# Attention scan buffers and the low key operand in the stick-breaking attention of the first block

A Trainium2 kernel in raw Bass, reviewed for correctness before it was run.

## The reference

~~~python
import math
import jax, jax.numpy as jnp
from jax import lax
import numpy as np
D_MODEL = 1024
BATCH = 1
SEQ = 1024
DEPTH = 1
PLE_DIM = 256
D_POOL = D_MODEL // 2
POOL_WINDOWS = (2, 4, 8, 16)
N_POOL_GROUPS = len(POOL_WINDOWS)
POOL_GROUP_DIM = D_POOL // N_POOL_GROUPS
SB_HEADS = 8
SB_HEAD_DIM = 64
D_SB = SB_HEADS * SB_HEAD_DIM
Q_BLOCK = 128
D_FF = ((8 * D_MODEL // 3 + 255) // 256) * 256
D_IN = D_POOL + 3 * D_SB + 2 * D_MODEL
RMS_EPS = 1e-6
def rms_norm(x, gain):
    xf = x.astype(jnp.float32)
    inv = lax.rsqrt(jnp.mean(xf * xf, axis=-1, keepdims=True) + RMS_EPS)
    return (xf * inv * gain.astype(jnp.float32)).astype(x.dtype)
def pool_mixer(u, w_pool, pool_scale):
    B, S, _ = u.shape
    uf = u.astype(jnp.float32)
    csum = jnp.cumsum(uf, axis=1)
    t = jnp.arange(S, dtype=jnp.int32)
    outs = []
    for g, w in enumerate(POOL_WINDOWS):
        sl = slice(g * POOL_GROUP_DIM, (g + 1) * POOL_GROUP_DIM)
        cg = csum[..., sl]
        prev = jnp.pad(cg, ((0, 0), (w, 0), (0, 0)))[:, :S]
        count = jnp.minimum(t + 1, w).astype(jnp.float32)[None, :, None]
        outs.append((cg - prev) / count - uf[..., sl])
    pooled = jnp.stack(outs, axis=2).astype(u.dtype)
    mixed = jnp.einsum('bsgc,gcd->bsgd', pooled, w_pool).reshape(B, S, D_POOL)
    return mixed * pool_scale
def stick_breaking_attention(q, k, v):
    B, H, S, dh = q.shape
    n_blk = S // Q_BLOCK
    scale = 1.0 / math.sqrt(dh)
    q_blocks = q.reshape(B, H, n_blk, Q_BLOCK, dh).transpose(2, 0, 1, 3, 4)
    starts = jnp.arange(n_blk, dtype=jnp.int32) * Q_BLOCK
    k_pos = jnp.arange(S, dtype=jnp.int32)
    def one_block(args):
        q_i, start = args
        z = jnp.einsum('bhqd,bhkd->bhqk', q_i, k).astype(jnp.float32) * scale
        t_pos = start + jnp.arange(Q_BLOCK, dtype=jnp.int32)
        mask = k_pos[None, :] < t_pos[:, None]
        log_fail = jnp.where(mask, jax.nn.log_sigmoid(-z), 0.0)
        suffix = lax.cumsum(log_fail, axis=3, reverse=True) - log_fail
        a = jnp.where(mask, jnp.exp(jax.nn.log_sigmoid(z) + suffix), 0.0)
        return jnp.einsum('bhqk,bhkd->bhqd', a.astype(v.dtype), v)
    out = lax.map(one_block, (q_blocks, starts))
    return out.transpose(1, 2, 0, 3, 4).reshape(B, H, S, dh)
def first_inputs(seed: int = 0) -> dict:
    key = jax.random.key(seed)
    ks = jax.random.split(key, 20)
    f32 = jnp.float32
    def nrm(k, shape, fan_in):
        return jax.random.normal(k, shape, f32) * (fan_in ** -0.5)
    def gain(k, shape):
        return jnp.ones(shape, f32) + 0.02 * jax.random.normal(k, shape, f32)
    return {
        "x": jax.random.normal(ks[0], (BATCH, SEQ, D_MODEL), f32),
        "p": jax.random.normal(ks[1], (DEPTH, BATCH, SEQ, PLE_DIM), f32),
        "norm_mix": gain(ks[2], (DEPTH, D_MODEL)),
        "w_in": nrm(ks[3], (DEPTH, D_MODEL, D_IN), D_MODEL),
        "w_pool": nrm(ks[4], (DEPTH, N_POOL_GROUPS, POOL_GROUP_DIM, POOL_GROUP_DIM), POOL_GROUP_DIM),
        "pool_scale": gain(ks[5], (DEPTH, D_POOL)),
        "w_branch_a": nrm(ks[6], (DEPTH, D_POOL, D_MODEL), D_POOL),
        "w_branch_b": nrm(ks[7], (DEPTH, D_SB, D_MODEL), D_SB),
        "w_out": nrm(ks[8], (DEPTH, D_MODEL, D_MODEL), D_MODEL),
        "norm_ffn": gain(ks[9], (DEPTH, D_MODEL)),
        "w_ffn_gate": nrm(ks[10], (DEPTH, D_MODEL, D_FF), D_MODEL),
        "w_ffn_up": nrm(ks[11], (DEPTH, D_MODEL, D_FF), D_MODEL),
        "w_ffn_down": nrm(ks[12], (DEPTH, D_FF, D_MODEL), D_FF),
        "norm_ple": gain(ks[13], (DEPTH, D_MODEL)),
        "w_ple_gate": nrm(ks[14], (DEPTH, D_MODEL, D_MODEL), D_MODEL),
        "w_ple_proj": nrm(ks[15], (DEPTH, PLE_DIM, D_MODEL), PLE_DIM),
        "norm_final": gain(ks[16], (D_MODEL,)),
    }
def first_block(x, p, norm_mix, w_in, w_pool, pool_scale, w_branch_a, w_branch_b, w_out,
              norm_ffn, w_ffn_gate, w_ffn_up, w_ffn_down, norm_ple, w_ple_gate, w_ple_proj,
              norm_final):
    B, S, _ = x.shape
    split_at = [D_POOL, D_POOL + D_SB, D_POOL + 2 * D_SB, D_POOL + 3 * D_SB,
                D_POOL + 3 * D_SB + D_MODEL]
    for i in range(DEPTH):
        h = rms_norm(x, norm_mix[i])
        proj = h @ w_in[i]
        u_pool, q, k, v, g_a, g_b = jnp.split(proj, split_at, axis=-1)
        y_a = pool_mixer(u_pool, w_pool[i], pool_scale[i])
        to_heads = lambda t: t.reshape(B, S, SB_HEADS, SB_HEAD_DIM).transpose(0, 2, 1, 3)
        y_b = stick_breaking_attention(to_heads(q), to_heads(k), to_heads(v))
        y_b = y_b.transpose(0, 2, 1, 3).reshape(B, S, D_SB)
        merged = (jax.nn.sigmoid(g_a) * (y_a @ w_branch_a[i])
                  + jax.nn.sigmoid(g_b) * (y_b @ w_branch_b[i]))
        x = x + merged @ w_out[i]
        h = rms_norm(x, norm_ffn[i])
        x = x + (jax.nn.silu(h @ w_ffn_gate[i]) * (h @ w_ffn_up[i])) @ w_ffn_down[i]
        gate = jax.nn.sigmoid(rms_norm(x, norm_ple[i]) @ w_ple_gate[i])
        x = x + gate * (p[i] @ w_ple_proj[i])
    return rms_norm(x, norm_final)
ML_H = 4
ML_HD = D_MODEL // 8
ML_W = ML_H * ML_HD
ML_CONV = 4
ML_CHUNK = 64
ATT_H = 8
ATT_KV = 2
ATT_HD = 64
ATT_W = ATT_H * ATT_HD
WINDOW = 128
ATT_BLOCK = WINDOW
ROPE_THETA = 10000.0
MIX_W = ML_W + ATT_W
IN_COLS = 4 * ML_W + 2 * ML_H + ATT_W + 2 * ATT_KV * ATT_HD
D_FF_2 = 2816
FFN_CONV = 3
N_MOD = 6
def rms_norm_2(x, g):
    xf = x.astype(jnp.float32)
    y = xf * lax.rsqrt(jnp.mean(xf * xf, axis=-1, keepdims=True) + RMS_EPS)
    return (y * g.astype(jnp.float32)).astype(x.dtype)
def causal_dwconv(x, w, b):
    k_len, ch = w.shape
    y = lax.conv_general_dilated(
        x, w[:, None, :].astype(x.dtype), window_strides=(1,),
        padding=((k_len - 1, 0),), dimension_numbers=("NWC", "WIO", "NWC"),
        feature_group_count=ch)
    return y + b.astype(x.dtype)
def rope(x, pos):
    half = x.shape[-1] // 2
    inv = ROPE_THETA ** (-jnp.arange(half, dtype=jnp.float32) / half)
    ang = pos.astype(jnp.float32)[:, None] * inv[None, :]
    cos = jnp.cos(ang)[None, :, None, :]
    sin = jnp.sin(ang)[None, :, None, :]
    xf = x.astype(jnp.float32)
    x1, x2 = xf[..., :half], xf[..., half:]
    return jnp.concatenate([x1 * cos - x2 * sin, x2 * cos + x1 * sin], axis=-1)
def sliding_window_attention(q, k, v, sinks):
    B, S, H, D = q.shape
    G = k.shape[2]
    R = H // G
    nb = S // ATT_BLOCK
    qb = q.reshape(B, nb, ATT_BLOCK, G, R, D)
    kb = k.reshape(B, nb, ATT_BLOCK, G, D)
    vb = v.reshape(B, nb, ATT_BLOCK, G, D)
    pad = ((0, 0), (1, 0), (0, 0), (0, 0), (0, 0))
    kband = jnp.concatenate([jnp.pad(kb, pad)[:, :-1], kb], axis=2)
    vband = jnp.concatenate([jnp.pad(vb, pad)[:, :-1], vb], axis=2)
    s = jnp.einsum('bnqgrd,bnkgd->bngrqk', qb, kband) * (1.0 / math.sqrt(D))
    qi = jnp.arange(ATT_BLOCK)[:, None] + ATT_BLOCK
    kj = jnp.arange(2 * ATT_BLOCK)[None, :]
    rel = qi - kj
    band = (rel >= 0) & (rel < WINDOW)
    kpos = jnp.arange(nb)[:, None, None] * ATT_BLOCK + kj[None] - ATT_BLOCK
    valid = band[None] & (kpos >= 0)
    s = jnp.where(valid[None, :, None, None], s, -jnp.inf)
    sk = sinks.astype(jnp.float32).reshape(G, R)[None, None, :, :, None, None]
    m = jnp.maximum(jnp.max(s, axis=-1, keepdims=True), sk)
    p = jnp.exp(s - m)
    denom = jnp.sum(p, axis=-1, keepdims=True) + jnp.exp(sk - m)
    p = p / denom
    o = jnp.einsum('bngrqk,bnkgd->bnqgrd', p, vband)
    return o.reshape(B, S, H, D)
def mlstm_chunkwise(q, k, v, i_pre, logf):
    B, S, H, D = q.shape
    L = ML_CHUNK
    nc = S // L
    to_c = lambda t: t.reshape(B, nc, L, H, D).transpose(1, 0, 3, 2, 4)
    to_cg = lambda t: t.reshape(B, nc, L, H).transpose(1, 0, 3, 2)
    causal = jnp.tril(jnp.ones((L, L), dtype=bool))
    def step(carry, xs):
        C, n, m = carry
        qc, kc, vc, ic, fc = xs
        b = jnp.cumsum(fc, axis=-1)
        dmat = jnp.where(causal, b[..., :, None] - b[..., None, :] + ic[..., None, :], -jnp.inf)
        m_inter = b + m[..., None]
        m_t = jnp.maximum(m_inter, jnp.max(dmat, axis=-1))
        w_inter = jnp.exp(m_inter - m_t)
        sqk = jnp.einsum('bhtd,bhsd->bhts', qc, kc) * jnp.exp(dmat - m_t[..., None])
        num = jnp.einsum('bhts,bhsd->bhtd', sqk, vc) + \
            w_inter[..., None] * jnp.einsum('bhvk,bhtk->bhtv', C, qc)
        den = jnp.sum(sqk, axis=-1) + w_inter * jnp.einsum('bhk,bhtk->bht', n, qc)
        h = num / jnp.maximum(jnp.abs(den), jnp.exp(-m_t))[..., None]
        b_last = b[..., -1]
        g = b_last[..., None] - b + ic
        m_new = jnp.maximum(b_last + m, jnp.max(g, axis=-1))
        decay = jnp.exp(b_last + m - m_new)
        ws = jnp.exp(g - m_new[..., None])
        C_new = decay[..., None, None] * C + jnp.einsum('bhsv,bhsk->bhvk', vc * ws[..., None], kc)
        n_new = decay[..., None] * n + jnp.einsum('bhs,bhsk->bhk', ws, kc)
        return (C_new, n_new, m_new), h
    init = (jnp.zeros((B, H, D, D), jnp.float32), jnp.zeros((B, H, D), jnp.float32),
            jnp.zeros((B, H), jnp.float32))
    _, hs = lax.scan(step, init, (to_c(q), to_c(k), to_c(v), to_cg(i_pre), to_cg(logf)))
    return hs.transpose(1, 0, 3, 2, 4).reshape(B, S, H, D)
def token_mixer(h, w_in, ml_conv_w, ml_conv_b, ml_i_b, ml_f_b, ml_norm_g,
                attn_sinks, attn_norm_g, w_out):
    B, S, _ = h.shape
    proj = h @ w_in
    cuts = [2 * ML_W, 3 * ML_W, 4 * ML_W, 4 * ML_W + 2 * ML_H, 4 * ML_W + 2 * ML_H + ATT_W]
    qk_ml, v_ml, o_ml, gates, q_at, kv_at = jnp.split(proj, cuts, axis=-1)
    qk_ml = jax.nn.silu(causal_dwconv(qk_ml, ml_conv_w, ml_conv_b)).astype(jnp.float32)
    q_ml = qk_ml[..., :ML_W].reshape(B, S, ML_H, ML_HD)
    k_ml = qk_ml[..., ML_W:].reshape(B, S, ML_H, ML_HD) * (1.0 / math.sqrt(ML_HD))
    v_ml = v_ml.astype(jnp.float32).reshape(B, S, ML_H, ML_HD)
    gates = gates.astype(jnp.float32)
    i_pre = gates[..., :ML_H] + ml_i_b.astype(jnp.float32)
    logf = jax.nn.log_sigmoid(gates[..., ML_H:] + ml_f_b.astype(jnp.float32))
    h_ml = mlstm_chunkwise(q_ml, k_ml, v_ml, i_pre, logf)
    h_ml = rms_norm_2(h_ml, ml_norm_g)
    h_ml = h_ml * jax.nn.sigmoid(o_ml.astype(jnp.float32).reshape(B, S, ML_H, ML_HD))
    h_ml = h_ml.reshape(B, S, ML_W).astype(h.dtype)
    pos = jnp.arange(S)
    q_at = rope(q_at.reshape(B, S, ATT_H, ATT_HD), pos)
    k_at = rope(kv_at[..., :ATT_KV * ATT_HD].reshape(B, S, ATT_KV, ATT_HD), pos)
    v_at = kv_at[..., ATT_KV * ATT_HD:].astype(jnp.float32).reshape(B, S, ATT_KV, ATT_HD)
    o_at = sliding_window_attention(q_at, k_at, v_at, attn_sinks).reshape(B, S, ATT_W)
    o_at = rms_norm_2(o_at, attn_norm_g).astype(h.dtype)
    return jnp.concatenate([h_ml, o_at], axis=-1) @ w_out
def conv_ffn(h, w_up, conv_w, conv_b, w_down):
    u = causal_dwconv(h @ w_up, conv_w, conv_b)
    g, val = u[..., :D_FF_2], u[..., D_FF_2:]
    return (jax.nn.gelu(g, approximate=True) * val) @ w_down
def second_inputs(seed: int = 0) -> dict:
    key = jax.random.key(seed)
    ks = jax.random.split(key, 24)
    f32 = jnp.float32
    nrm = lambda k, shp, s: jax.random.normal(k, shp, f32) * s
    gain = lambda k, shp: 1.0 + 0.05 * jax.random.normal(k, shp, f32)
    L = DEPTH
    f_bias = jnp.linspace(3.0, 6.0, ML_H, dtype=f32)[None, :] + nrm(ks[7], (L, ML_H), 0.1)
    return {
        "x": nrm(ks[0], (BATCH, SEQ, D_MODEL), 1.0),
        "c": nrm(ks[1], (BATCH, D_MODEL), 1.0),
        "w_ada": nrm(ks[2], (L, D_MODEL, N_MOD * D_MODEL), 0.5 * D_MODEL ** -0.5),
        "b_ada": nrm(ks[3], (L, N_MOD * D_MODEL), 0.02),
        "pre_mix_g": gain(ks[4], (L, D_MODEL)),
        "w_in": nrm(ks[5], (L, D_MODEL, IN_COLS), D_MODEL ** -0.5),
        "ml_conv_w": nrm(ks[6], (L, ML_CONV, 2 * ML_W), ML_CONV ** -0.5),
        "ml_conv_b": nrm(ks[8], (L, 2 * ML_W), 0.02),
        "ml_i_b": nrm(ks[9], (L, ML_H), 0.1),
        "ml_f_b": f_bias,
        "ml_norm_g": gain(ks[10], (L, ML_H, ML_HD)),
        "attn_sinks": nrm(ks[11], (L, ATT_H), 1.0),
        "attn_norm_g": gain(ks[12], (L, ATT_W)),
        "w_out": nrm(ks[13], (L, MIX_W, D_MODEL), MIX_W ** -0.5),
        "post_mix_g": gain(ks[14], (L, D_MODEL)),
        "pre_ffn_g": gain(ks[15], (L, D_MODEL)),
        "w_up": nrm(ks[16], (L, D_MODEL, 2 * D_FF_2), D_MODEL ** -0.5),
        "ffn_conv_w": nrm(ks[17], (L, FFN_CONV, 2 * D_FF_2), FFN_CONV ** -0.5),
        "ffn_conv_b": nrm(ks[18], (L, 2 * D_FF_2), 0.02),
        "w_down": nrm(ks[19], (L, D_FF_2, D_MODEL), D_FF_2 ** -0.5),
        "post_ffn_g": gain(ks[20], (L, D_MODEL)),
    }
def second_block(x, c, w_ada, b_ada, pre_mix_g, w_in, ml_conv_w, ml_conv_b, ml_i_b,
              ml_f_b, ml_norm_g, attn_sinks, attn_norm_g, w_out, post_mix_g,
              pre_ffn_g, w_up, ffn_conv_w, ffn_conv_b, w_down, post_ffn_g):
    c_act = jax.nn.silu(c)
    for l in range(DEPTH):
        mod = c_act @ w_ada[l] + b_ada[l]
        sh1, sc1, g1, sh2, sc2, g2 = [t[:, None, :] for t in jnp.split(mod, N_MOD, axis=-1)]
        h = rms_norm_2(x, pre_mix_g[l]) * (1.0 + sc1) + sh1
        y = token_mixer(h, w_in[l], ml_conv_w[l], ml_conv_b[l], ml_i_b[l], ml_f_b[l],
                        ml_norm_g[l], attn_sinks[l], attn_norm_g[l], w_out[l])
        x = x + g1 * rms_norm_2(y, post_mix_g[l])
        h = rms_norm_2(x, pre_ffn_g[l]) * (1.0 + sc2) + sh2
        y = conv_ffn(h, w_up[l], ffn_conv_w[l], ffn_conv_b[l], w_down[l])
        x = x + g2 * rms_norm_2(y, post_ffn_g[l])
    return x
def setup_inputs(seed=0):
    out = dict(first_inputs(seed))
    for name, value in second_inputs(seed + 1).items():
        if name != "x":
            out[name + "_2"] = value
    return out
def reference(
    x, p, norm_mix, w_in, w_pool, pool_scale, w_branch_a, w_branch_b, w_out, norm_ffn,
    w_ffn_gate, w_ffn_up, w_ffn_down, norm_ple, w_ple_gate, w_ple_proj, norm_final, c_2,
    w_ada_2, b_ada_2, pre_mix_g_2, w_in_2, ml_conv_w_2, ml_conv_b_2, ml_i_b_2, ml_f_b_2,
    ml_norm_g_2, attn_sinks_2, attn_norm_g_2, w_out_2, post_mix_g_2, pre_ffn_g_2, w_up_2,
    ffn_conv_w_2, ffn_conv_b_2, w_down_2, post_ffn_g_2,
):
    x = first_block(
        x, p, norm_mix, w_in, w_pool, pool_scale, w_branch_a, w_branch_b, w_out, norm_ffn,
        w_ffn_gate, w_ffn_up, w_ffn_down, norm_ple, w_ple_gate, w_ple_proj, norm_final,
    )
    return second_block(
        x, c_2, w_ada_2, b_ada_2, pre_mix_g_2, w_in_2, ml_conv_w_2, ml_conv_b_2, ml_i_b_2,
        ml_f_b_2, ml_norm_g_2, attn_sinks_2, attn_norm_g_2, w_out_2, post_mix_g_2, pre_ffn_g_2,
        w_up_2, ffn_conv_w_2, ffn_conv_b_2, w_down_2, post_ffn_g_2,
    )
_drawn_inputs = setup_inputs
def setup_inputs(seed=0):
    import zlib
    import numpy as np
    out = dict(_drawn_inputs(seed))
    spreads = {}
    factors = {'norm_mix': 4.479,
     'pool_scale': 6.354,
     'norm_ffn': 4.471,
     'norm_ple': 200.0,
     'norm_final': 2.759,
     'pre_mix_g_2': 3.991,
     'ml_conv_b_2': 64.0,
     'ml_i_b_2': 200.0,
     'ml_norm_g_2': 24.983,
     'attn_sinks_2': 51.912,
     'attn_norm_g_2': 15.416,
     'post_mix_g_2': 10.343,
     'pre_ffn_g_2': 2.919,
     'ffn_conv_b_2': 7.697,
     'post_ffn_g_2': 11.192}
    for name, (base, spread) in spreads.items():
        noise = np.random.default_rng([zlib.crc32(name.encode()), seed]).standard_normal(out[name].shape)
        drawn = base * np.exp(spread * noise) if base else spread * noise
        out[name] = __import__('jax').numpy.asarray(drawn.astype(out[name].dtype))
    for name, factor in factors.items():
        out[name] = (out[name] * factor).astype(out[name].dtype)
    return out
~~~

## The kernel before

This version passed the check below.

Parts that the change does not touch are left out, as marked.

~~~python
from contextlib import ExitStack
import numpy as np
import concourse.bass as bass
from concourse import mybir
F32 = mybir.dt.float32
F32R = mybir.dt.float32r
BF16 = mybir.dt.bfloat16
ACT = mybir.ActivationFunctionType
ALU = mybir.AluOpType
AX = mybir.AxisListType
P = 128
T = 1024
D = 1024
KD = D // P
NB = T // P
HALF = 512
NH = T // HALF
EPS = 1e-6
NEG = -1e30
WINDOWS = (2, 4, 8, 16)
D_SB = 512
SB_DIM = 64
D_FF = 2816
KF = D_FF // P
ML_H, ML_D = 4, 128
ML_CONV = 4
AT_H, AT_KV, AT_DIM = 8, 2, 64
FFN_CONV = 3
TAIL = 3
FFN_GROUP = 2
EXACT_FROM = 16.0
VEC = {}
# ... lines 33 to 43 left out
N_VEC = _columns()
CONST = {}
N_CONST = 0
# ... lines 47 to 49 left out
def constants():
# ... lines 51 to 73 left out
    rope = np.concatenate([np.tile(cos, (4, 1)), np.tile(sin, (4, 1))], axis=1)
    return table, masks, late, np.ascontiguousarray(rope)
SHARED = {name: place for place, names in {
    "sigmoids": ("fail", "beta"),
    "weights": ("weight_hi", "y_part", "u_raw"),
    "weight_lows": ("weight_lo", "y"),
# ... lines 80 to 103 left out
class Signals:
# ... lines 105 to 108 left out
    def sem(self, name):
        name = SHARED.get(name, name)
        if name not in self.sems:
            self.sems[name] = self.stack.enter_context(self.nc.semaphore("s_" + name))
# ... lines 113 to 136 left out
class Pairs:
    def __init__(self, mem):
        self.mem, self.n, self.place, self.emptied = mem, 0, {}, [()] * 4
    def take(self, use, emptied):
        i = self.n % 4
        self.n += 1
        self.place[use] = i
        before, self.emptied[i] = self.emptied[i], emptied
        return before
    def begin(self, n, emptied):
        self.n, self.emptied = n, list(emptied)
# ... lines 148 to 152 left out
N_GROUPS = KF // FFN_GROUP
KH = KD // 2
HID_LAST = KF - FFN_GROUP
# ... lines 156 to 162 left out
FF_ORDER = first_ffn_order()
UP_LOW, SUM_2, DIFF_3, SUM_1, UP_HIGH, GATE_HIGH, DIFF_4 = range(7)
PRODUCTS = range(7)
def down_behind(i):
    return i // 2 - 1 if i % 2 == 0 and 2 <= i < HID_LAST else None
PAIR_OF = {"a": "gu", "b": "gu2"}
DOWN_OF = {"a": "w_down", "b": "w_down2"}
SLOTS_OF = {"a": "down", "b": "down2"}
PLAIN = 2
# ... lines 172 to 236 left out
def mixing_chunks():
    chunks = []
    for j in range(4):
        for g, par, before in ((1, 0, False), (1, 0, True), (1, 1, False), (1, 1, True), (0, 0, False), (0, 1, False)):
            for n in range(4 * g, 4 * g + 4):
                chunks.append((j, par, g, before, n, 0, 4) if before else (j, par, g, before, n, 4 * g, n - 4 * g + 1))
    return chunks
CHUNKS = mixing_chunks()
PER_PAIR = len(CHUNKS) // 4
QUADS = [CHUNKS[i][:4] for i in range(0, len(CHUNKS), 4)]
SUMS = [(j, par, g) for j, par, g, before in QUADS if g == 0 or before]
def chunk_where(fits):
    return max(i for i, (j, par, g, before, _, first, _) in enumerate(CHUNKS) if fits(j, par, g, first // 4))
def quad_where(fits):
    return max(q for q, (j, par, g, _) in enumerate(QUADS) if fits(j, par, g))
def sum_of(quad):
    return SUMS.index(QUADS[quad][:3])
MIX_AFTER = 3
def two_blocks(nc, io, known=None):
    with ExitStack() as ctx:
        S = Signals(nc, ctx, known)
# ... lines 258 to 264 left out
        def sb_in(scope, name, shape, dt=F32):
            return scope.enter_context(nc.sbuf_tensor(name, shape, dt))
# ... lines 267 to 272 left out
        mod = sb("mod", [P, 6 * KD])
        gain = sb("gain", [P, 4 * KD])
        final_gain = sb("final_gain", [P, 4, KD])
        eps_col = sb("eps_col", [P, 2])
        w_raw = sb("w_raw", [P, 2, 1024])
        w_hi = sb("w_hi", [P, 2, 1024], F32R)
        w_lo = sb("w_lo", [P, 2, 1024], F32R)
        tmp = sb("tmp_mem", [P, 2, T])
        norm_row = sb("norm_row", [P, T])
        h_hi = sb("h_hi", [P, KD, T], F32R)
        h_lo = sb("h_lo", [P, KD, T], F32R)
        psum = ctx.enter_context(nc.psum_tensor("psum_mem", [P, 8, HALF], F32))
        pairs = Pairs(psum)
        first = ExitStack()
        x_first = sb_in(first, "x_first", [P, KD, T])
        masks = sb_in(first, "masks", [P, P])
        first.close()
        outer = ExitStack()
        raw = ExitStack()
        yb_raw = sb_in(raw, "yb_raw", [P, 4, T])
        attn = ExitStack()
        q_both = [sb_in(attn, f"q_both{par}", [P, T], F32R) for par in range(2)]
        k_twice = [sb_in(attn, f"k_twice{par}", [P, T], F32R) for par in range(2)]
        k_low = sb_in(attn, "k_low", [P, T], F32R)
        v_parts = [sb_in(attn, f"v_parts{i}", [P, NB, 2, P], F32R) for i in range(2)]
        v_raw = sb_in(attn, "v_raw", [P, HALF])
        weight_hi = [sb_in(attn, f"weight_hi{i}", [P, 4, HALF], F32R) for i in range(2)]
        weight_lo = [sb_in(attn, f"weight_lo{i}", [P, 4, HALF], F32R) for i in range(2)]
        beta = [sb_in(attn, f"beta{i}", [P, HALF]) for i in range(4)]
        fail = [sb_in(attn, f"fail{i}", [P, HALF + 1]) for i in range(2)]
        left = [sb_in(attn, f"left{i}", [P, HALF + 1]) for i in range(3)]
        carry = sb_in(attn, "carry", [P, 4])
        attn.close()
        raw.close()
        ya_lo = sb_in(outer, "ya_lo", [P, 4, T], F32R)
        yb_hi = sb_in(outer, "yb_hi", [P, 4, T], F32R)
        yb_lo = sb_in(outer, "yb_lo", [P, 4, T], F32R)
        ya_hi = sb_in(outer, "ya_hi", [P, 4, T], F32R)
        PAD = 16
        pool_scope = ExitStack()
        u_mem = [sb_in(pool_scope, f"u_mem{i}", [P, T + 128])[:, 0:PAD + T] for i in range(3)]
        pl_hi = [sb_in(pool_scope, f"pl_hi{i}", [P, T], F32R) for i in range(2)]
        pl_lo = [sb_in(pool_scope, f"pl_lo{i}", [P, T], F32R) for i in range(2)]
        pool_scope.close()
        merged = sb_in(outer, "merged", [P, KD, T])
        ada_raw = [sb_in(outer, f"ada_raw{i}", [P, HALF]) for i in range(2)] + [merged[:, KD - 1, HALF:T]]
        ada_sum = [sb_in(outer, f"ada_sum{i}", [P, HALF]) for i in range(2)]
        c_silu = sb_in(outer, "c_silu", [P, KD])
        outer.close()
        resident = ExitStack()
        x1 = sb_in(resident, "x_block1", [P, KD, T])
        ff1 = ExitStack()
        form_hi_mem = sb_in(ff1, "form_hi", [P, 3, KH, HALF], F32R)
# ... lines 326 to 347 left out
        CP = ML_CONV - 1
# ... lines 349 to 355 left out
        CHUNK_ROWS = slice(64, 96)
# ... lines 357 to 372 left out
        HG = AT_H // AT_KV
# ... lines 374 to 393 left out
        GATES = 16
        BESIDE = (GATES,) + tuple(range(16))
        def steps_beside(at_step):
            return 3 if at_step < NB else 2
        STEPS_FIRST, STEPS_BETWEEN, STEPS_CHUNK = 4, 8, 4
        OPENED = (2, 2, 5, 5)
        GATED_FROM = OPENED
        CLOCK_VALUES, CLOCK_NORM, CLOCK_CHUNK, CLOCK_END = 5, 38, 8, 11
        EARLY = 5
        MID_POOL = (2, 5, 7)
# ... lines 404 to 415 left out
        BACK_FORMS = (SUM_2, DIFF_3, GATE_HIGH)
# ... lines 417 to 427 left out
        END_BANKS, SUM_BANK, NORM_BANKS, ADDED_BANKS = 4, 4, (5, 0), (6, 7)
        END_POOL = ((5, 6, 7), (5, 6, 7))
        END_ADDED = (6, 4)
# ... lines 431 to 440 left out
        def half_of(n):
            return slice(n * HALF, (n + 1) * HALF)
        def head_rows(par):
            return slice(64 * par, 64 * par + 64)
        def block_of(b):
            return slice(b * P, (b + 1) * P)
        def bank(b):
            return psum[:, b, :]
        carried = {i for i, (_, _, g, before, _, _, _) in enumerate(CHUNKS) if g == 1 and not before}
        N_ADA = 6 * NH
        ADA_AFTER = (4, 5, 3, 2)
        N_RAW = len(ada_raw)
# ... lines 453 to 474 left out
        def two_rows(q, late=0):
            return slice(KH * late + 2 * q, KH * late + 2 * q + 2)
        def back_form(mem, of_h, j, q):
            if j == SUM_1:
# ... lines 479 to 503 left out
        LAST = len(CHUNKS) - 1
        at_end = {
            "first": [("inv", ("a", 1, "square")), ("inv_v", ("a", 1)), ("sum", ("a", 1)), ("row_v", ("a", 5))],
            "attn": [("y", len(SUMS) - 1), ("weight_lo", LAST), ("mixed", len(QUADS) - 1)],
        }
        def tensor(e):
# ... lines 510 to 518 left out
            def keep_clock(out, n):
                for _ in range(n):
                    e.matmul(out[:, 0:P], const("ones"), const("ident"), start=True, stop=True, skip_group_check=True)
            def project(use, n, rhs, emptied, blocks=range(KD), beside=0, row_read=None):
                for event in pairs.take(use, emptied):
                    w.wait_ge(*event)
                keep_clock(pairs.half(use, 0), beside)
                i = n % 2
                for at, b in enumerate(blocks):
                    high, low = w_hi[:, i, block_of(b)], w_lo[:, i, block_of(b)]
                    x_high, x_low, events = rhs[at]
# ... lines 530 to 542 left out
                unit_end[n] = ("full", use)
            def one(name, use, rhs, emptied, blocks=range(KD), row_read=None):
                for _ in project(use, take(name), rhs, emptied, blocks, row_read=row_read):
                    pass
            def two(names, uses, rhs, emptied, beside=0):
# ... lines 548 to 555 left out
            def sum_partitions(stage, row, emptied, event=None, beside=0):
                use = ("sum", stage)
                for before in pairs.take(use, emptied):
                    w.wait_ge(*before)
                keep_clock(pairs.half(use, 0), beside)
                if event:
                    w.wait_ge(*event)
                for half in range(NH):
                    e.matmul(pairs.half(use, half), const("ones"), row[:, half_of(half)], start=True, stop=True,
                             skip_group_check=True).then_inc(*S.of("sum", (stage, half)))
            def halved(use, n, half, rhs, blocks=range(KD)):
                i, cols = n % 2, half_of(half)
                for at, b in enumerate(blocks):
                    high, low = w_hi[:, i, block_of(b)], w_lo[:, i, block_of(b)]
                    x_high, x_low, events = rhs(at, half)
# ... lines 571 to 637 left out
                        else:
                            w.wait_ge("u_raw", half)
                        w.wait_ge("w_hi", n)
                        for k in range(KD):
                            high, low = w_hi[:, i, block_of(k)], w_lo[:, i, block_of(k)]
                            e.matmul(out, high, h_hi[:, k, cols], start=k == 0, stop=False, skip_group_check=True)
                            e.matmul(out, high, h_lo[:, k, cols], start=False, stop=False, skip_group_check=True)
                            w.wait_ge("w_lo", n)
                            made = e.matmul(out, low, h_hi[:, k, cols], start=False, stop=k == KD - 1,
                                            skip_group_check=True)
                            if k == KD - 1:
                                made.then_inc(*S.of("u_full", (g, half)))
                                if half == NH - 1:
                                    unit_end[n] = ("u_full", (g, half))
                            yield
                            yield
            def score(i):
                j, par, g, before, n, first, blocks = CHUNKS[i]
                z = bank(i % 2)[:, 0:blocks * P]
                if i >= 2:
                    w.wait_ge("beta", i - 2)
                else:
                    w.wait_ge("raw", (0, 1, 0))
                half, keys, rows = first // 4, slice(first * P, (first + blocks) * P), head_rows(par)
                w.wait_ge("q_hi", (j, g, par))
                w.wait_ge("q_lo", (j, g, par))
                w.wait_ge("k_hi", (j, half, par))
                w.wait_ge("k_twice", (j, half, par))
                e.matmul(z, q_both[par][:, block_of(n)], k_twice[par][:, keys], start=True, stop=False,
                         skip_group_check=True)
                w.wait_ge("k_lo", (j, half, par))
                made = e.matmul(z, q_both[par][rows, block_of(n)], k_low[rows, keys], start=False, stop=before,
                                skip_group_check=True)
                if not before:
                    w.wait_ge("mask", "causal")
                    made = e.matmul(z[:, (blocks - 1) * P:], ident_bf[:, :], causal_bf[:, :], start=False, stop=True,
                                    skip_group_check=True)
                made.then_inc(*S.of("z", i))
            def turn_weights(i):
                blocks = CHUNKS[i][6]
                w.wait_ge("weight", i)
                if i >= 2:
                    w.wait_ge("weight_lo", i - 2)
                for b in range(blocks):
                    made = turn(bank(2 + i % 2)[:, block_of(b)], beta[i % 4][:, block_of(b)])
                made.then_inc(*S.of("weight_turned", i))
            def mix(q, b):
                j, par, g, before = QUADS[q]
                o, c0 = sum_of(q), 0 if before else b * P
                out, v = bank(4 + o % 2)[:, c0:HALF], v_parts[j % 2][:, (0 if before else 4 * g) + b, par, :]
                begins, ends = b == 0 and not (g == 1 and before), b == 3 and not (g == 1 and not before)
                for half in range(NH):
                    w.wait_ge("v_lo", (j, half, 1))
                w.wait_ge("weight_hi", 4 * q + 3)
                if begins:
# ... lines 693 to 760 left out
            def bank_emptied(of, i, j):
# ... lines 762 to 774 left out
                return (("gate", ("b", i - 2, 0)) if j == DIFF_3 else ("ffn_conv", (i - 2, 1)),)
            def product(i, j, blocks=range(KH), of="a"):
                for event in bank_emptied(of, i, j):
                    w.wait_ge(*event)
# ... lines 779 to 783 left out
                out, slot = gu_bank(i, j), j % 4
                for k in blocks:
                    high, low = (w_slot(mem, slot, of)[:, block_of(k)] for mem in (w_hi, w_lo))
                    for part, (wt, x) in enumerate(((high, form_hi(j, k, of)), (high, form_lo(j, k, of)),
# ... lines 788 to 793 left out
                        made = e.matmul(out, wt, x, start=j <= DIFF_3 and k == 0 and part == 0,
                                        stop=k == KH - 1 and part == 2, skip_group_check=True)
                if blocks[-1] == KH - 1:
                    made.then_inc(*S.of("full", (PAIR_OF[of], i, j)))
            def down_emptied(of, g, m):
# ... lines 799 to 991 left out
            def attend_scores(n, g):
# ... lines 993 to 999 left out
                for i in range(HG // 2):
                    cols = slice(i * 2 * P, i * 2 * P + width)
                    for b in range(2):
                        h, rows = g * HG + 2 * i + b, head_rows(b)
                        w.wait_ge("q_at", h // 2)
                        w.wait_ge("k_both", (g, b))
# ... lines 1006 to 1291 left out
        def scalar(e):
# ... lines 1293 to 1345 left out
            def cut_q(j, half, par):
                rows, cols = head_rows(par), half_of(half)
                w.wait_ge("raw", (j, 0, half))
                if j > 0:
                    w.wait_ge("z", chunk_where(lambda j2, par2, g, keys: (j2, par2, g) == (j - 1, par, half)))
                e.copy(q_both[par][rows, cols], tmp[rows, 0, cols]).then_inc(*S.of("q_hi", (j, half, par)))
            def cut_k(j, half, par):
                rows, cols = head_rows(par), half_of(half)
                w.wait_ge("raw", (j, 1, half))
                if j > 0:
                    w.wait_ge("z", chunk_where(lambda j2, par2, g, keys: (j2, par2, keys) == (j - 1, par, half)))
                e.copy(k_twice[par][rows, cols], tmp[rows, 1, cols]).then_inc(*S.of("k_hi", (j, half, par)))
                e.copy(k_twice[par][head_rows(1 - par), cols],
                       tmp[rows, 1, cols]).then_inc(*S.of("k_twice", (j, half, par)))
            def take_values(j, half):
                w.wait_ge("v_turned", (j, half))
                if j > 1:
                    w.wait_ge("mixed", quad_where(lambda j2, par, g: j2 == j - 2))
                keys = bank(6 + half).rearrange("p (b h d) -> p b h d", b=4, h=2)
                for par in range(2):
                    e.copy(v_parts[j % 2][:, 4 * half:4 * half + 4, par, head_rows(par)],
                           keys[:, :, par, :]).then_inc(*S.of("v_hi", (j, half, par)))
            def qkv_steps(j):
                for part in range(3):
# ... lines 1370 to 1380 left out
                        for k in range(KD):
                            yield
                            yield
                        if g == 0:
                            w.wait_ge("u_full", (g, half))
                            w.wait_ge("q_lo", (3, 0, 1))
                            e.copy(tmp[:, 0, half_of(half)], bank(6 + half)).then_inc(*S.of("u_raw", half))
            for par in range(2):
                cut_q(0, 1, par)
                cut_k(0, 1, par)
            for half in (1, 0):
                take_values(0, half)
            filler = iter(())
            for i in range(len(CHUNKS) + MIX_AFTER + 5):
                j, step = divmod(i, PER_PAIR)
                if step == 0 and j < 4:
                    for _ in filler:
                        pass
                    filler = qkv_steps(j + 1) if j < 3 else pool_steps()
                if i < len(CHUNKS):
                    width = CHUNKS[i][6] * P
                    z = bank(i % 2)[:, 0:width]
                    w.wait_ge("z", i)
                    if i >= 2:
                        w.wait_ge("left", i - 2)
                    e.activation(fail[i % 2][:, HALF - width:HALF], z, ACT.Sigmoid, bias=0.0,
                                 scale=-1.0).then_inc(*S.of("fail", i))
                    if i >= 4:
                        w.wait_ge("weight_turned", i - 4)
                    e.activation(beta[i % 4][:, 0:width], z, ACT.Sigmoid, bias=0.0,
                                 scale=1.0).then_inc(*S.of("beta", i))
                next(filler, None)
                if 0 <= i - 2 < len(CHUNKS):
                    t = i - 2
                    n, blocks, q = CHUNKS[t][4], CHUNKS[t][6], t // 4
                    w.wait_ge("weight_turned", t)
                    if q >= 2:
                        w.wait_ge("mixed", q - 2)
                    e.copy(weight_hi[q % 2][:, 0:blocks, block_of(n % 4)],
                           bank(2 + t % 2)[:, 0:blocks * P].rearrange("p (b t) -> p b t", t=P)
                           ).then_inc(*S.of("weight_hi", t))
                if i in carried:
                    n, first = CHUNKS[i][4], HALF - CHUNKS[i][6] * P
                    w.wait_ge("left", i)
                    e.copy(carry[:, n % 4:n % 4 + 1], left[i % 3][:, first:first + 1]).then_inc(*S.of("carry", i))
                q, b = divmod(i - 4 - MIX_AFTER, 4)
                if b == 3 and q >= 0 and QUADS[q][:3] in SUMS and (QUADS[q][2] == 0 or QUADS[q][3]):
                    o = sum_of(q)
                    j2, par, g = SUMS[o]
                    rows, cols = head_rows(par), half_of(g)
                    w.wait_ge("mixed", q)
                    e.copy(yb_raw[rows, j2, cols],
                           bank(4 + o % 2)[head_rows(1 - par), :]).then_inc(*S.of("y_part", o))
                next(filler, None)
                if j < 3 and step in (16, 17):
# ... lines 1436 to 1442 left out
            for _ in filler:
                pass
            for event in at_end["attn"]:
                w.wait_ge(*event)
            def mapped(g):
# ... lines 1448 to 1482 left out
            for m in range(KD):
# ... lines 1484 to 1486 left out
                for b, name in enumerate(("g_a", "g_b")):
# ... lines 1488 to 1490 left out
                    g = tmp[:, b, :]
                    e.activation(g, g, ACT.Sigmoid, bias=0.0, scale=1.0).then_inc(*S.of("g_sig", (m, b)))
                if m == KD - 1:
                    for k in range(4):
# ... lines 1495 to 1665 left out
            for m in range(6):
# ... lines 1667 to 1688 left out
                w.wait_ge("pg", m)
                e.activation(s, s, ACT.Sigmoid, bias=0.0, scale=1.0).then_inc(*S.of("pg_sig", m))
                w.wait_ge("x1", ("ple", m))
                if m >= 2:
# ... lines 1693 to 1708 left out
            def gate_row(m, half):
                s = tmp[:, (3 * m - 1) % 2, half_of(half)]
                w.wait_ge("pg", (m, half))
                e.activation(s, s, ACT.Sigmoid, bias=0.0, scale=1.0).then_inc(*S.of("pg_sig", (m, half)))
            def gate_square(m, half):
                w.wait_ge("x1", ("ple", m, half))
# ... lines 1715 to 1773 left out
            def gate_steps():
                f = slice(32, 36)
                w.wait_ge("gate_v", "min")
                e.activation(gate_e[f, :], gate_e[f, :], ACT.Exp, bias=0.0, scale=1.0).then_inc(*S.of("gate_a", "exp"))
# ... lines 1778 to 1834 left out
            def attend_scores(n, g):
                first = P if n == 0 else 0
                width = 2 * P - first
                hs = slice(g * HG, (g + 1) * HG)
                neg_max, row_sum, sink_e = (at_small[:, n % 2, i, hs] for i in (1, 2, 3))
                w.wait_ge("sink", (n, g))
# ... lines 1841 to 1950 left out
            for c in range(NB):
# ... lines 1952 to 1970 left out
                if c in OPENED:
                    w.own("vg_out")
                    for h in range(ML_H):
                        if OPENED[h] == c:
                            e.activation(sig_o[h][:, :], sig_o[h][:, :], ACT.Sigmoid, bias=0.0,
                                         scale=1.0).then_inc(*S.of("sig_o", h))
                    logarithms()
# ... lines 1978 to 1991 left out
            def out_row(m, half=None):
                whole = half is None
                cols = slice(0, T) if whole else half_of(half)
                out = pairs.whole(("out2", m)) if whole else pairs.half(("out2", m), half)
                key = m if whole else (m, half)
# ... lines 1997 to 2199 left out
        def vector(e):
# ... lines 2201 to 2241 left out
            def take_raw(j, part, half, src):
                cols = half_of(half)
                if j > 0:
                    for par in range(2):
                        w.wait_ge(("q_hi", "k_hi")[part], (j - 1, half, par))
                        w.own(("q_lo", "k_lo")[part])
                        if part == 1:
                            w.wait_ge("k_twice", (j - 1, half, par))
                w.own("inv_v")
                e.scalar_tensor_tensor(out=tmp[:, part, cols], in0=src, scalar=(SB_DIM ** -0.5, 1.0)[part],
                                       in1=norm_row[:, cols], op0=ALU.mult,
                                       op1=ALU.mult).then_inc(*S.of("raw", (j, part, half)))
            def cut_q(j, half, par):
                rows, other, cols = head_rows(par), head_rows(1 - par), half_of(half)
                w.wait_ge("q_hi", (j, half, par))
                e.tensor_tensor(q_both[par][other, cols], tmp[rows, 0, cols], q_both[par][rows, cols].bitcast(F32),
                                ALU.subtract).then_inc(*S.of("q_lo", (j, half, par)))
            def cut_k(j, half, par):
                rows, cols = head_rows(par), half_of(half)
                w.own("raw")
                if j > 0:
                    w.wait_ge("z", chunk_where(lambda j2, par2, g, keys: (j2, par2, keys) == (j - 1, par, half)))
                w.wait_ge("k_hi", (j, half, par))
                e.tensor_tensor(k_low[rows, cols], tmp[rows, 1, cols], k_twice[par][rows, cols].bitcast(F32),
                                ALU.subtract).then_inc(*S.of("k_lo", (j, half, par)))
            def values(j, half, src):
                if j == 0 and half == 0:
                    w.wait_ge("v_turned", (0, 1))
                elif j > 0:
                    w.wait_ge("v_turned", (j, 0) if half else (j - 1, 0 if j == 1 else 1))
                e.tensor_tensor(v_raw[:, :], src, norm_row[:, half_of(half)],
                                ALU.mult).then_inc(*S.of("v_raw", (j, half)))
            def take_values(j, half):
                keys = bank(6 + half).rearrange("p (b h d) -> p b h d", b=4, h=2)
                for par in range(2):
                    out = v_parts[j % 2][:, 4 * half:4 * half + 4, par, :]
                    w.wait_ge("v_hi", (j, half, 1))
                    e.tensor_tensor(out[:, :, head_rows(1 - par)], keys[:, :, par, :],
                                    out[:, :, head_rows(par)].bitcast(F32),
                                    ALU.subtract).then_inc(*S.of("v_lo", (j, half, par)))
            def qkv_steps(j):
                for part in range(3):
                    for half in range(NH):
                        for k in range(KD):
                            yield
                        w.wait_ge("qkv", (j, part, half))
                        if part < 2:
                            take_raw(j, part, half, bank(6 + half))
                        else:
                            values(j, half, bank(6 + half))
                            yield
                            take_values(j, half)
            def pool_steps():
                for _ in range(4 * KD):
                    yield
                    yield
            w.wait_ge("full", ("qkv", 1))
            for half in (1, 0):
                take_raw(0, 0, half, pairs.half(("qkv", 0), half))
                take_raw(0, 1, half, pairs.half(("qkv", 1), half))
            for par in range(2):
                cut_q(0, 1, par)
                cut_k(0, 1, par)
            w.wait_ge("full", ("qkv", 2))
            for half in (1, 0):
                values(0, half, pairs.half(("qkv", 2), half))
                take_values(0, half)
            filler = iter(())
            for i in range(2):
                e.memset(fail[i][:, HALF:HALF + 1], 1.0).then_inc(*S.of("fail_one", i))
            w.own("fail_one")
            for i in range(len(CHUNKS) + MIX_AFTER + 5):
                j, step = divmod(i, PER_PAIR)
                if step == 0 and j < 4:
                    for _ in filler:
                        pass
                    filler = qkv_steps(j + 1) if j < 3 else pool_steps()
                if i < len(CHUNKS):
                    before, n, width = CHUNKS[i][3], CHUNKS[i][4], CHUNKS[i][6] * P
                    first = HALF - width
                    w.wait_ge("fail", i)
                    if i >= 3:
                        w.wait_ge("weight", i - 3)
                        if (i - 3) in carried:
                            w.wait_ge("carry", i - 3)
                    if before:
                        w.wait_ge("carry", i - 4)
                    at = first if i in carried else first + 1
                    after = fail[i % 2][:, at:HALF + 1][:, ::-1]
                    e.tensor_tensor_scan(left[i % 3][:, at:HALF + 1][:, ::-1], after, after,
                                         carry[:, n % 4:n % 4 + 1] if before else 1.0, ALU.mult,
                                         ALU.min).then_inc(*S.of("left", i))
                next(filler, None)
                if 0 <= i - 2 < len(CHUNKS):
                    t = i - 2
                    n, blocks, q = CHUNKS[t][4], CHUNKS[t][6], t // 4
                    hi = weight_hi[q % 2][:, 0:blocks, block_of(n % 4)]
                    w.wait_ge("weight_hi", t)
                    if q >= 2:
                        w.wait_ge("mixed", q - 2)
                    e.tensor_tensor(weight_lo[q % 2][:, 0:blocks, block_of(n % 4)],
                                    bank(2 + t % 2)[:, 0:blocks * P].rearrange("p (b t) -> p b t", t=P),
                                    hi.bitcast(F32), ALU.subtract).then_inc(*S.of("weight_lo", t))
                q, b = divmod(i - 4 - MIX_AFTER, 4)
                if b == 3 and q >= 0 and (QUADS[q][2] == 0 or QUADS[q][3]):
                    o = sum_of(q)
                    j2, par, g = SUMS[o]
                    rows, cols = head_rows(par), half_of(g)
                    y_rows = yb_raw[rows, j2, cols]
                    w.wait_ge("y_part", o)
                    e.tensor_tensor(y_rows, y_rows, bank(4 + o % 2)[rows, :], ALU.add).then_inc(*S.of("y", o))
                next(filler, None)
# ... lines 2354 to 2359 left out
                elif j < 4 and step in (2, 3):
                    cut_q(j, 0, step - 2)
            for event in at_end["attn"]:
                w.wait_ge(*event)
            for u in u_mem:
# ... lines 2365 to 2439 left out
            def take_modulation(q):
                cols = slice(q * KH, (q + 1) * KH)
                w.wait_ge("full", ("mod", q))
                e.tensor_tensor(mod[:, cols], pairs.whole(("mod", q))[:, 0:KH], vec("b_ada", q * KH, KH),
# ... lines 2444 to 2767 left out
            def rotate(s):
# ... lines 2769 to 2781 left out
                if s == 4:
                    w.own("q_at")
                    for g in range(AT_KV):
                        for par in range(2):
                            e.tensor_copy(k_both[g][head_rows(par), :],
                                          tmp[head_rows(g), 0, :]).then_inc(*S.of("k_both", (g, par)))
            for s in range(5):
                rotate(s)
# ... lines 2790 to 2795 left out
            def attend_scores(n, g):
                first = P if n == 0 else 0
                width = 2 * P - first
                hs = slice(g * HG, (g + 1) * HG)
                row_max, neg_max, _, sink_e = (at_small[:, n % 2, i, hs] for i in range(4))
                if n >= 2:
# ... lines 2802 to 2870 left out
            def gate_steps():
                f = slice(32, 36)
                w.wait_ge("vg_out", (16, 0))
                w.wait_ge("vg_out", (16, 1))
# ... lines 2875 to 3272 left out
        def gpsimd(e):
            w = Await(S, e)
            taken, done = [0], [0]
            def ahead(n):
                while done[0] < min(taken[0] + n, len(units)):
                    c = done[0]
                    done[0] += 1
                    i, width = c % 2, unit_width[c]
                    w.wait_ge("w_hi", c)
                    if c >= 2:
                        w.wait_ge(*unit_end[c - 2])
                    e.tensor_tensor(w_lo[:, i, 0:width], w_raw[:, i, 0:width], w_hi[:, i, 0:width].bitcast(F32),
                                    ALU.subtract).then_inc(*S.of("w_lo", c))
            def unit():
                taken[0] += 1
                ahead(1)
            def add_square(stage, k, row, t):
                w.wait_ge("square", (stage, k))
                w.wait_ge(*(("square", (stage, 0)) if k == 1 else added(stage, k - 1)))
                e.tensor_tensor(row, row, t, ALU.add).then_inc(*S.of("row_g", (stage, k)))
            ahead(2)
            taken[0] = 2
            ahead(1)
            for event in at_end["first"]:
                w.wait_ge(*event)
            unit()
            def qkv_steps(j):
                for part in range(3):
                    unit()
                    for half in range(NH):
                        for k in range(KD):
                            yield
                        if part == 2:
                            yield
            def pool_steps():
                for g in range(2):
                    unit()
                    for _ in range(2 * KD):
                        yield
                        yield
            filler = iter(())
            for i in range(len(CHUNKS)):
                j, step = divmod(i, PER_PAIR)
                if step == 0 and j < 4:
                    for _ in filler:
                        pass
                    filler = qkv_steps(j + 1) if j < 3 else pool_steps()
                next(filler, None)
                width = CHUNKS[i][6] * P
                kept = beta[i % 4][:, 0:width]
                w.wait_ge("left", i)
                w.wait_ge("beta", i)
                e.tensor_tensor(kept, kept, left[i % 3][:, HALF + 1 - width:HALF + 1],
                                ALU.mult).then_inc(*S.of("weight", i))
                next(filler, None)
            for _ in filler:
                pass
            for event in at_end["attn"]:
                w.wait_ge(*event)
            unit()
# ... lines 3333 to 3915 left out
SCRATCH = {"x_park": (KD, P, T), "row_park": (P, T), "o_park": (4, P, T), "gate_i": (4, T), "gate_f": (4, T),
           "chunk_end": (2, 32), "chunk_m": (2, 4, 8), "m_rows": (32, P), "w_rows": (32, P), "decay_row": (32,)}
def build(nc, arrays, known=None):
    io = {}
    for name, v in arrays.items():
        io[name] = nc.dram_tensor(f"in_{name}", v.shape, F32, kind="ExternalInput").ap()
    for name, shape in SCRATCH.items():
        io[name] = nc.dram_tensor(name, shape, F32, kind="Internal").ap()
    io["out"] = nc.dram_tensor("out_dram", (KD, P, T), F32, kind="ExternalOutput").ap()
# ... lines 3925 to 3935 left out
~~~

## The change

The low part of the keys gets one tensor per head parity, with the other head's rows zeroed once. The correction matmul of each score chunk then contracts all 128 rows, like the main one. The separate `fail` buffers are dropped: the scalar engine writes its sigmoid straight into the three rotating `left` buffers and the vector engine scans them in place. The space that `fail` frees pays for the second `k_low`.

~~~diff
--- before.py
+++ after.py
@@ -292,15 +292,14 @@
         yb_raw = sb_in(raw, "yb_raw", [P, 4, T])
         attn = ExitStack()
         q_both = [sb_in(attn, f"q_both{par}", [P, T], F32R) for par in range(2)]
         k_twice = [sb_in(attn, f"k_twice{par}", [P, T], F32R) for par in range(2)]
-        k_low = sb_in(attn, "k_low", [P, T], F32R)
+        k_low = [sb_in(attn, f"k_low{par}", [P, T], F32R) for par in range(2)]
         v_parts = [sb_in(attn, f"v_parts{i}", [P, NB, 2, P], F32R) for i in range(2)]
         v_raw = sb_in(attn, "v_raw", [P, HALF])
         weight_hi = [sb_in(attn, f"weight_hi{i}", [P, 4, HALF], F32R) for i in range(2)]
         weight_lo = [sb_in(attn, f"weight_lo{i}", [P, 4, HALF], F32R) for i in range(2)]
         beta = [sb_in(attn, f"beta{i}", [P, HALF]) for i in range(4)]
-        fail = [sb_in(attn, f"fail{i}", [P, HALF + 1]) for i in range(2)]
         left = [sb_in(attn, f"left{i}", [P, HALF + 1]) for i in range(3)]
         carry = sb_in(attn, "carry", [P, 4])
         attn.close()
         raw.close()
@@ -657,17 +656,18 @@
                 if i >= 2:
                     w.wait_ge("beta", i - 2)
                 else:
                     w.wait_ge("raw", (0, 1, 0))
-                half, keys, rows = first // 4, slice(first * P, (first + blocks) * P), head_rows(par)
+                half, keys = first // 4, slice(first * P, (first + blocks) * P)
                 w.wait_ge("q_hi", (j, g, par))
                 w.wait_ge("q_lo", (j, g, par))
                 w.wait_ge("k_hi", (j, half, par))
                 w.wait_ge("k_twice", (j, half, par))
                 e.matmul(z, q_both[par][:, block_of(n)], k_twice[par][:, keys], start=True, stop=False,
                          skip_group_check=True)
+                w.wait_ge("k_zero", par)
                 w.wait_ge("k_lo", (j, half, par))
-                made = e.matmul(z, q_both[par][rows, block_of(n)], k_low[rows, keys], start=False, stop=before,
+                made = e.matmul(z, q_both[par][:, block_of(n)], k_low[par][:, keys], start=False, stop=before,
                                 skip_group_check=True)
                 if not before:
                     w.wait_ge("mask", "causal")
                     made = e.matmul(z[:, (blocks - 1) * P:], ident_bf[:, :], causal_bf[:, :], start=False, stop=True,
@@ -1400,11 +1400,13 @@
                 if i < len(CHUNKS):
                     width = CHUNKS[i][6] * P
                     z = bank(i % 2)[:, 0:width]
                     w.wait_ge("z", i)
-                    if i >= 2:
-                        w.wait_ge("left", i - 2)
-                    e.activation(fail[i % 2][:, HALF - width:HALF], z, ACT.Sigmoid, bias=0.0,
+                    if i >= 3:
+                        w.wait_ge("weight", i - 3)
+                        if (i - 3) in carried:
+                            w.own("carry")
+                    e.activation(left[i % 3][:, HALF - width:HALF], z, ACT.Sigmoid, bias=0.0,
                                  scale=-1.0).then_inc(*S.of("fail", i))
                     if i >= 4:
                         w.wait_ge("weight_turned", i - 4)
                     e.activation(beta[i % 4][:, 0:width], z, ACT.Sigmoid, bias=0.0,
@@ -2261,9 +2263,9 @@
                 w.own("raw")
                 if j > 0:
                     w.wait_ge("z", chunk_where(lambda j2, par2, g, keys: (j2, par2, keys) == (j - 1, par, half)))
                 w.wait_ge("k_hi", (j, half, par))
-                e.tensor_tensor(k_low[rows, cols], tmp[rows, 1, cols], k_twice[par][rows, cols].bitcast(F32),
+                e.tensor_tensor(k_low[par][rows, cols], tmp[rows, 1, cols], k_twice[par][rows, cols].bitcast(F32),
                                 ALU.subtract).then_inc(*S.of("k_lo", (j, half, par)))
             def values(j, half, src):
                 if j == 0 and half == 0:
                     w.wait_ge("v_turned", (0, 1))
@@ -2306,11 +2308,8 @@
             for half in (1, 0):
                 values(0, half, pairs.half(("qkv", 2), half))
                 take_values(0, half)
             filler = iter(())
-            for i in range(2):
-                e.memset(fail[i][:, HALF:HALF + 1], 1.0).then_inc(*S.of("fail_one", i))
-            w.own("fail_one")
             for i in range(len(CHUNKS) + MIX_AFTER + 5):
                 j, step = divmod(i, PER_PAIR)
                 if step == 0 and j < 4:
                     for _ in filler:
@@ -2319,16 +2318,14 @@
                 if i < len(CHUNKS):
                     before, n, width = CHUNKS[i][3], CHUNKS[i][4], CHUNKS[i][6] * P
                     first = HALF - width
                     w.wait_ge("fail", i)
-                    if i >= 3:
-                        w.wait_ge("weight", i - 3)
-                        if (i - 3) in carried:
-                            w.wait_ge("carry", i - 3)
                     if before:
                         w.wait_ge("carry", i - 4)
+                    e.memset(left[i % 3][:, HALF:HALF + 1], 1.0).then_inc(*S.of("fail_one", i))
+                    w.own("fail_one")
                     at = first if i in carried else first + 1
-                    after = fail[i % 2][:, at:HALF + 1][:, ::-1]
+                    after = left[i % 3][:, at:HALF + 1][:, ::-1]
                     e.tensor_tensor_scan(left[i % 3][:, at:HALF + 1][:, ::-1], after, after,
                                          carry[:, n % 4:n % 4 + 1] if before else 1.0, ALU.mult,
                                          ALU.min).then_inc(*S.of("left", i))
                 next(filler, None)
@@ -3294,8 +3291,10 @@
             taken[0] = 2
             ahead(1)
             for event in at_end["first"]:
                 w.wait_ge(*event)
+            for par in range(2):
+                e.memset(k_low[par][head_rows(1 - par), :].bitcast(F32), 0.0).then_inc(*S.of("k_zero", par))
             unit()
             def qkv_steps(j):
                 for part in range(3):
                     unit()
~~~

## The check

The check is the build for the chip, then a run in the instruction-level simulator with its race detector on. The run must end, and the outputs must be finite and agree with the reference within bounds. The ways it can end:

A. it passes
B. a data race: two accesses to the same memory (SBUF, PSUM or DRAM) that nothing orders, a PSUM bank conflict among them
C. a semaphore race: a wait that different increments can meet, or an increment or clear that is not ordered with a wait and can change what the wait sees
D. deadlock or hang: instructions wait on each other for ever, whether the build finds the cycle, the simulator stops, or the run times out
E. NaN or inf turns up in an output or on the way
F. wrong values: finite, but they differ from the reference by more than the check allows
G. a read of memory that was never written or still holds another tile's data, or an access out of bounds
H. the build refuses the kernel: no space, an operand or instruction that the hardware rules do not allow, or a check of the builder such as low-precision accumulation
I. the chip stops the program with an error

## The review, before the run

**Rotation of `left`.** Trip i writes `left[i % 3]` three times: the scalar sigmoid (columns HALF-width to HALF), the vector memset (column HALF), and the scan. The old contents have two readers.
- The gpsimd product of chunk i-3 is covered on the scalar side by `w.wait_ge("weight", i - 3)`.
- The carry copy of chunk i-3 is a scalar instruction, covered by `w.own("carry")`.

The vector engine no longer waits for either itself. It waits for `fail` i, which the scalar raises only after both waits, so the memset and scan are ordered transitively. The memset column HALF is read by `weight` i-3 and is covered the same way. Scalar and memset columns are disjoint.

**Deadlock.** The scalar now waits for `weight` i-3 at the top of trip i. In trip i-1 it already waited for `weight_turned` of t = i-3, which follows that product. The new wait adds no edge the program lacked. `w.own("carry")` waits only for copies already issued.

**Scan in place.** Inputs and output are the same reversed access pattern, so each element is read before its own slot is written. The memset is followed by `w.own("fail_one")`. The seed element gives 1.0, or 1.0 times the carry. Where `at = first + 1`, column `first` keeps a raw sigmoid. The product reads from HALF+1-width = first+1, and only carried chunks copy column `first`, so nobody reads it. `fail_one` now counts 96 increments, all from vector in order.

**PSUM.** The z banks are still released by `beta` i-2, which comes after the `fail` activation of the same chunk. This is unchanged.

**`k_low` values.** `q_both[par]` holds the high part in `head_rows(par)` and the low part in the other rows. The new full contraction adds q_lo times zero. The q_lo rows are waited for and finite. The memset covers all T columns of `head_rows(1 - par)`, while `cut_k` writes `head_rows(par)`, so the two are disjoint. Tensor waits for `k_zero` and `k_lo`. Reuse in the next j waits for the z of the same parity and half, which matches the new tensor. `rows` is not used again in `score`.

**Space.** The removed `fail` is 2 × 2052 bytes per partition, and the second `k_low` adds 4096. The attention scope does not grow.

**Aliases.** From the scope base:
- `yb_raw`, `q_both` and `k_twice` fill 32768 bytes, exactly over `x_first`.
- `k_low[0]` starts at 32768, on top of `masks` (512 bytes).
- `beta[2]` and `beta[3]` now lie under `ada_raw[2]` and `ada_raw[0]`, where `fail` lay before.

The later phases visible here wait for `at_end["attn"]`, whose `y`, `weight_lo` and `mixed` events imply that all turns, products and scans are done. A load of `ada_raw` gated on something earlier would be exposed, but those lines are not shown.

**Least trusted place.** The gpsimd memset of `k_low[0]`, rows 64 to 127, overwrites part of `masks` much earlier than any write did before. Previously the first write to those columns was vector's `cut_k` for half 0. The memset waits only for `at_end["first"]`: `inv`, `inv_v`, `sum` and `row_v`. The copy from `masks` to `causal_bf` is in omitted lines and is not on gpsimd. If it precedes the last norm events on scalar or vector, it is ordered; if it follows them, this is a race. `masks` sits in the scope those events close, and copying it before the norm ends is the natural place.

**Build rules.** The memset writes an F32R tensor through `.bitcast(F32)`. A check that insists on F32R producers for F32R matmul operands could object, though zero is exact in either format. `k_zero` is one more semaphore in a kernel that already shares names through `SHARED`. The Trainium skill overview gives 256 per core, and the total in use cannot be counted from the visible lines. Partition starts of 0 and 64 are used elsewhere.

**Numerics.** The same products and the same scan are computed, so no drift is expected.

Chances: A 69%, B 12%, C 1%, D 2%, E 1%, F 2%, G 2%, H 10%, I 1%.

Forecast: A

## The result

The version failed with a data race.

~~~text
RaceCondition: Serialization hazard (Pool instruction with Q7 core 4 writing SBUF partitions 64-79 then Pool instruction with Q7 core 0 writing SBUF partitions 64-79): the earlier instruction is Pool instruction #8 and engine Pool is only synchronized with Pool instructions through #7 when the current instruction issues; two Q7 cores both reading, or both writing, the same 16 SBUF partitions at the same time can corrupt data and hang the Pool engine (seen on trn2 hardware). Make the Pool engine wait for the earlier instruction's completion before it issues the current one.
Earlier instruction:
I-22466 :  PL TensorTensor wait:S[s_full]>=1 out=[dt.float32r@w_lo_set:[[2048, 128], [1, 1024]]] in=[dt.float32@w_raw_set:[[2048, 128], [1, 1024]], dt.float32@w_hi_set:[[2048, 128], [1, 1024]]] op=AluOpType.subtract  update:S[s_w_lo]++1
Current instruction:
I-22471 :  PL Memset wait:S[s_row_v]>=5 out=[dt.float32@k_low0_set+65536:[[1024, 64], [1, 1024]]] mode=Const constant=0  update:S[s_k_zero]++1
~~~

## The repair

A later version passed the same check. Against the failing version:

~~~diff
--- before.py
+++ after.py
@@ -3286,20 +3286,22 @@
             def add_square(stage, k, row, t):
                 w.wait_ge("square", (stage, k))
                 w.wait_ge(*(("square", (stage, 0)) if k == 1 else added(stage, k - 1)))
                 e.tensor_tensor(row, row, t, ALU.add).then_inc(*S.of("row_g", (stage, k)))
             ahead(2)
             taken[0] = 2
             ahead(1)
             for event in at_end["first"]:
                 w.wait_ge(*event)
+            w.own("w_lo")
             for par in range(2):
                 e.memset(k_low[par][head_rows(1 - par), :].bitcast(F32), 0.0).then_inc(*S.of("k_zero", par))
+                w.own("k_zero")
             unit()
             def qkv_steps(j):
                 for part in range(3):
                     unit()
                     for half in range(NH):
                         for k in range(KD):
                             yield
                         if part == 2:
                             yield
~~~

## Why

**The fault.** The change adds two Pool memsets right after the `at_end["first"]` waits:

`e.memset(k_low[par][head_rows(1 - par), :].bitcast(F32), 0.0)`

For `par` 0 the rows are `head_rows(1)`, partitions 64 to 127. The printed operand agrees: offset 65536 = 64 × 1024, with 64 partitions.

The GPSIMD engine is eight cores that each take 16 partitions. The message shows how the start partition sets the split:
- An instruction that starts at partition 0 gives partitions 64-79 to core 4.
- The memset that starts at partition 64 gives the same 64-79 to core 0.

**The earlier instruction.** Counting the Pool preamble, `ahead(2)` issues c = 0 and 1. Then `taken[0] = 2` and `ahead(1)` issue c = 2, which uses slot 2 % 2 = 0. That matches the printed TensorTensor: `w_lo_set` with no offset, 128 partitions, 1024 columns, waiting on `s_full` >= 1 (`unit_end[0]`).

**The missing order.** Between c = 2 and the memset the Pool waits only for `inv`, `inv_v`, `sum` and `row_v`. None of these makes it wait for its own `w_lo` of c = 2, so the tool finds it synchronised only through #7. Program order does not help, because core 0 can finish its share of c = 2 (partitions 0-15) and start the memset while core 4 still writes 64-79. The two tensors do not overlap. The hazard is two cores writing the same partitions at once, whatever the bytes.

In the part shown, the Pool instructions before this point and in the attention loop use all partitions from 0, so each core kept to its own partitions. The memset of `k_low[0]` breaks that.

**The repair.** `w.own("w_lo")` makes the Pool wait for its own `w_lo` increments, c = 2 included, before the first memset. That is the reported pair, and the message asks for exactly this wait. It is a real ordering on completion, so it cures the fault.

`w.own("k_zero")` guards the other side, which the failing run never reached. The following `unit()` issues c = 3 over 128 partitions. Core 4 has no share in a 64-partition memset, so it could write 64-79 while core 0 still zeroes them. The visible waits of c = 3 (`w_hi` 3 and `unit_end[1]`) do not name `k_zero`.

By the same rule it is the `par` 0 memset that must be complete before c = 3. The `par` 1 memset starts at partition 0, so cores 0 to 3 get the same partitions as in a full instruction. It also touches none of the partitions of the `par` 0 memset. The wait after it, on the last trip, looks redundant (not run).

The repair changes nothing about in-place scanning, the dropped `fail` buffers, the `masks` overlap or the bitcast memset. The passing run accepts those parts as they stood.

**Not settled.** No run has only one of the added waits, so the need for `w.own("k_zero")` is derived. The body of `own` is not printed; its meaning is read from its uses and from the passing run.

## On a chip

Possibly, if the two instructions overlap in time: the tool message says that two Q7 cores writing the same 16 partitions at once can corrupt data and hang the Pool engine, and that this was seen on trn2 hardware. The Trainium skill's GPSIMD Engine Reference supports part of the cause, since consecutive Pool instructions are no barrier between cores. It gives core k the partitions 16k to 16k+15 and names no shift with the start partition, so both the split and the harm from two writers rest on the message alone, and this kernel was not run on a chip.

## The review in hindsight

The review picked the right instruction as least trusted, the Pool memset of `k_low[0]`, rows 64 to 127, but the order it questioned there was against the copy from `masks`. The question of order against the Pool's own previous instruction was never asked.

The place where the fault slipped by is "Partition starts of 0 and 64 are used elsewhere." As a build rule that is right, but the start partition was considered only there. The visible uses of 64-row halves are on the tensor, scalar and vector engines. In the visible Pool code of this phase, `w_lo[:, i, 0:width]` and `beta[i % 4][:, 0:width]` start at partition 0.

Listing the Pool stream around the insertion would have raised the question: a full-height `w_lo` cut, four waits on other engines' events, a memset from partition 64, one from partition 0, then another full-height cut, with no wait on the Pool's own completion on either side.

The other points the review closed, including the scan in place and the `left` rotation, held in the repaired run. Its open doubts about `masks` and the bitcast led to no error there.

## What to carry to other kernels

When a GPSIMD instruction that starts above partition 0 is added to a stream of full-height ones, work out which core serves which partitions; in the run above the split counted from the instruction's start partition. If a different core gets the same 16 partitions in an earlier or later Pool instruction, not just the adjacent one, with both instructions reading them or both writing them, and no completion wait separates the two, put a wait on the earlier one's completion between them, even when the tensors do not overlap. Check both sides of the inserted instruction, because the checker reported only the first pair.
